# A change to a kernel

A Trainium2 kernel in Tile for eight cores. Each change is traced through the code before it is run; then its result is given, and at the end why.

## The inputs

From the reference program:

~~~python
D_MODEL = 1024
BATCH = 1
SEQ = 128
DEPTH = 2
DEC_BATCH = 1
DEC_SEQ = 512
PAST_LEN = 128
GRID_W = 64
FNET_GROUPS = 4
FNET_GDIM = 64
FNET_WIDTH = FNET_GROUPS * FNET_GDIM
RET_HEADS = 6
RET_DK = 64
RET_DV = 64
HG_HEADS = 6
HG_DK = 64
HG_DV = 64
RET_WIDTH = RET_HEADS * RET_DV
HG_WIDTH = HG_HEADS * HG_DV
MIX_WIDTH = FNET_WIDTH + RET_WIDTH + HG_WIDTH
IN_SIZES = (FNET_WIDTH,
            RET_HEADS * RET_DK, RET_HEADS * RET_DK, RET_WIDTH, RET_WIDTH,
            HG_HEADS * HG_DK, HG_HEADS * HG_DK, HG_HEADS * HG_DK, HG_WIDTH, HG_WIDTH)
IN_WIDTH = sum(IN_SIZES)
D_FF = -(-(8 * D_MODEL) // (3 * 256)) * 256
CHUNK = 64
ROPE_BASE = 10000.0
LN_EPS = 1e-5
N_MOD = 6
ALPHA = (2 * DEPTH) ** 0.25
BETA = (8 * DEPTH) ** -0.25
kernel_name = "hybrid_fnet_retnet_hgrn2_diffusion_step"
_drawn_inputs = setup_float32
def setup_float32(seed: int = 0) -> dict:
    key = jax.random.key(0)
    ks = jax.random.split(key, 17)
    f32 = jnp.float32
    def nrm(k, shape, s):
        return s * jax.random.normal(k, shape, f32)
    base_decay = np.log(-np.log(1.0 - 2.0 ** (-5.0 - np.arange(RET_HEADS))))
    return {
        "x_prompt": nrm(ks[0], (BATCH, SEQ, D_MODEL), 1.0),
        "x_sample": nrm(ks[1], (DEC_BATCH, DEC_SEQ, D_MODEL), 1.0),
        "c": nrm(ks[2], (DEC_BATCH, D_MODEL), 1.0),
        "state_ret": nrm(ks[3], (DEC_BATCH, DEPTH, 2, RET_HEADS, RET_DK, RET_DV), 0.5),
        "state_hgrn": nrm(ks[4], (DEC_BATCH, DEPTH, 2, HG_HEADS, HG_DK, HG_DV), 0.5),
        "c_ctx": nrm(ks[5], (D_MODEL,), 1.0),
        "w_mod": nrm(ks[6], (DEPTH, D_MODEL, N_MOD * D_MODEL), 0.5 * D_MODEL ** -0.5),
        "b_mod": nrm(ks[7], (DEPTH, N_MOD * D_MODEL), 0.02),
        "w_in": nrm(ks[8], (DEPTH, D_MODEL, IN_WIDTH), D_MODEL ** -0.5),
        "w_out": nrm(ks[9], (DEPTH, MIX_WIDTH, D_MODEL), BETA * MIX_WIDTH ** -0.5),
        "ret_log_decay": jnp.asarray(base_decay, f32) + nrm(ks[10], (DEPTH, 2, RET_HEADS), 0.05),
        "hg_lower_bound": nrm(ks[11], (2, DEPTH, HG_HEADS * HG_DK), 1.0),
        "ln_g": 1.0 + nrm(ks[12], (DEPTH, 2, D_MODEL), 0.02),
        "ln_b": nrm(ks[13], (DEPTH, 2, D_MODEL), 0.02),
        "w_gate": nrm(ks[14], (DEPTH, D_MODEL, D_FF), D_MODEL ** -0.5),
        "w_up": nrm(ks[15], (DEPTH, D_MODEL, D_FF), D_MODEL ** -0.5),
        "w_down": nrm(ks[16], (DEPTH, D_FF, D_MODEL), BETA * D_FF ** -0.5),
    }
def setup_float32(seed=0):
    import zlib
    import numpy as np
    out = dict(_drawn_inputs(seed))
    spreads = {}
    factors = {'state_ret': 7.103, 'state_hgrn': 169.257}
    for name, (base, spread) in spreads.items():
        noise = np.random.default_rng([zlib.crc32(name.encode()), seed]).standard_normal(out[name].shape)
        drawn = base * np.exp(spread * noise) if base else spread * noise
        out[name] = __import__('jax').numpy.asarray(drawn.astype(out[name].dtype))
    for name, factor in factors.items():
        out[name] = (out[name] * factor).astype(out[name].dtype)
    return out
def setup_inputs():
    return {k: jnp.asarray(v).astype(jnp.bfloat16) for k, v in setup_float32(0).items()}
~~~

## The kernel

This version passes the check below. Parts that the changes do not touch are left out, as marked.

~~~python
import numpy as np
import ml_dtypes
import concourse.bass as bass
from concourse import mybir
BF = mybir.dt.bfloat16
F32 = mybir.dt.float32
U8 = mybir.dt.uint8
AF = mybir.ActivationFunctionType
ALU = mybir.AluOpType
NBF = ml_dtypes.bfloat16
EIGHT = ("core_a", "core_b", "hbm")
ALPHA = float(4.0 ** 0.25)
EPS = 1e-5
CLAMP = -40.0
NL = 7
def input_shard_spec():
    return {
        "w_gate": (None, None, EIGHT),
        "w_up": (None, None, EIGHT),
    }
def _constants():
    c = {}
# ... lines 23 to 59 left out
    ang = np.concatenate([np.tile(inv[:, None] * (pos // 64)[None], (2, 1)), np.tile(inv[:, None] * (pos % 64)[None], (2, 1))], 0)
# ... lines 61 to 71 left out
        cp = (r % 4) * 16 + np.arange(16)
# ... lines 73 to 78 left out
def kernel(tc, ins, outs):
    nc = tc.nc
    G = [list(range(8))]
    V, S, P, PE = nc.vector, nc.scalar, nc.gpsimd, nc.tensor
# ... lines 83 to 87 left out
    with ExitStack() as es:
        cp = es.enter_context(tc.sbuf_pool(name="const", bufs=1))
        wp = es.enter_context(tc.sbuf_pool(name="wts", bufs=1))
        ap = es.enter_context(tc.sbuf_pool(name="act", bufs=1))
        rp = es.enter_context(tc.sbuf_pool(name="rot", bufs=2))
        pp = es.enter_context(tc.psum_pool(name="pp", bufs=2))
        sg = es.enter_context(tc.psum_pool(name="sg", bufs=4))
        def raw(pool, tag, cols, name):
            return pool.tile([128, cols], BF, name=name, tag=tag)[:, :]
        def k3(a, k):
            return a.rearrange("p (k t) -> p k t", k=k)
        def dbl(name):
            return pp.tile([128, 1024], F32, name=name, tag="pp")
        def sgl(name, dt=F32):
            return sg.tile([128, 512 if dt == F32 else 1024], dt, name=name, tag="sg")
        def mm(out, lhsT, rhs, first, last):
            PE.matmul(out, lhsT, rhs, start=first, stop=last)
        sva = cp.tile([16, 128], BF, name="sva")
        svl = cp.tile([64, 128], BF, name="svl")
        svb = cp.tile([96, 128], BF, name="svb")
# ... lines 108 to 113 left out
        def const(name, shape, dt, arr, eng=None):
            tl = cp.tile(shape, dt, name=name)
            npdt = NBF if dt == BF else np.uint8
            src = nc.inline_tensor(np.ascontiguousarray(arr.reshape(128, -1)).astype(npdt), name="ct_" + name)
            dst = tl[:] if len(shape) == 2 else tl[:].rearrange("p a b -> p (a b)") if len(shape) == 3 else tl[:].rearrange("p a b c -> p (a b c)")
            (eng or nc.sync).dma_start(out=dst, in_=src[:, :])
            return tl
# ... lines 121 to 123 left out
        def load_wm(l, lo, hi):
            nt = (hi - lo) // 8
            for h in range(0, nt, 2):
                o = 16 * lo + 128 * h
                nc.sync.dma_start(out=wmod[l][:, :, o:o + 256], in_=ins["w_mod"][l, :, bass.ds(pid * (128 * nt) + 128 * (lo + h), 256)].rearrange("(k p) n -> p k n", p=128))
        load_wm(0, 0, 16)
        lgb = cp.tile([128, 4], BF, name="lgb")
        hl = cp.tile([128, 2], BF, name="hl")
        nc.sync.dma_start(out=svb[:], in_=ins["b_mod"][:, :].rearrange("l (k p) -> (l k) p", p=128))
        def load_win(l, gate=None):
            wt = k3(raw(wp, "wt", 4096, f"wt{l}"), 8)
            wv = wp.tile([128, 8, 192], BF, name=f"wv{l}", tag="wv")
            wu = wp.tile([128, 8, 128], BF, name=f"wu{l}", tag="wu")
# ... lines 137 to 140 left out
            W = ins["w_in"]
            off = {"rq": 256, "rk": 640, "rv": 1024, "rg": 1408, "hq": 1792, "hff": 2176, "hfb": 2560, "hi": 2944, "hg": 3328}
            def ld(dst, base):
                nc.sync.dma_start(out=dst, in_=W[l, :, bass.ds(hd * 64 + base, 64)].rearrange("(k p) n -> p k n", p=128))
# ... lines 145 to 154 left out
            for h in range(2):
                nc.sync.dma_start(out=wu[:, :, 64 * h:64 * h + 64], in_=W[l, :, bass.ds(g0 + 128 * h, 64)].rearrange("(k p) n -> p k n", p=128))
            return wt, wv, wu
        win = [load_win(0)]
        nc.sync.dma_start(out=lgb[:], in_=ins["ret_log_decay"][:, :, bass.ds(hd, 1)].rearrange("l a o -> o (l a)").to_broadcast([128, 4]))
        xo = raw(ap, "hallp", 1024, "xo")[0:80, :]
        nc.sync.dma_start(out=xo[0:16, :], in_=ins["x_prompt"][0, bass.ds(pid * 16, 16), :])
        nc.sync.dma_start(out=xo[16:80, :], in_=ins["x_sample"][0, bass.ds(pid * 64, 64), :])
        mfc = const("mf", [128, NL, 128], BF, con["mf"])
        mbc = const("mb", [128, NL, 128], BF, con["mb"])
        tri = const("tri", [128, 5, 128], BF, con["tri"])
        nc.sync.dma_start(out=svl[0:32, :], in_=ins["ln_g"][:, :, :].rearrange("l a (k p) -> (l a k) p", p=128))
        nc.sync.dma_start(out=svl[32:64, :], in_=ins["ln_b"][:, :, :].rearrange("l a (k p) -> (l a k) p", p=128))
        for d in range(2):
            nc.sync.dma_start(out=hl[64 * d:64 * d + 64, :], in_=ins["hg_lower_bound"][d, :, bass.ds(hd * 64, 64)].rearrange("l p -> p l"))
        mask = const("mask", [128, NL, 128], U8, con["mask"])
        rope = const("rope", [128, 2, 640], BF, con["rope"])
        hmask = const("hmask", [128, NL, 128], BF, con["hmask"])
        wdft = cp.tile([128, 64], BF, name="wdft")
        wdd = nc.inline_tensor(con["wdft"].astype(NBF), name="ct_wdft")
        nc.sync.dma_start(out=wdft[:], in_=wdd[bass.ds(pid, 1), :, :].rearrange("o p n -> (o p) n"))
        s0 = []
        for l in range(2):
            tl = cp.tile([128, 2, 64], BF, name=f"s0_{l}")
            for d in range(2):
                nc.sync.dma_start(out=tl[64 * d:64 * d + 64, 0, :], in_=ins["state_ret"][0, l, d, bass.ds(hd, 1), :, :].rearrange("o d v -> (o d) v"))
                nc.sync.dma_start(out=tl[64 * d:64 * d + 64, 1, :], in_=ins["state_hgrn"][0, l, d, bass.ds(hd, 1), :, :].rearrange("o d v -> (o d) v"))
            s0.append(tl)
        d128 = const("d128", [128, 2, 128], BF, con["d128"])
        d512 = const("d512", [128, 4, 2, 512], BF, con["d512"])
        load_wm(0, 16, 48)
        load_wm(1, 0, 48)
        def load_wo(l):
            wo = k3(raw(wp, "wo", 8192, "wo"), 8)
            W = ins["w_out"]
            nc.sync.dma_start(out=wo[0:64, 0:6, :], in_=W[l, 256:640, :].rearrange("(r p) n -> p r n", p=64))
            nc.sync.dma_start(out=wo[64:128, 0:6, :], in_=W[l, 640:1024, :].rearrange("(r p) n -> p r n", p=64))
            nc.sync.dma_start(out=wo[:, 6:8, :], in_=W[l, 0:256, :].rearrange("(h p) n -> p h n", p=128))
            return wo
        def load_gu(l):
            gu = raw(wp, "gu", 6144, "gu")
            wg, wu = k3(gu[:, 0:2816], 8), k3(gu[:, 2816:5632], 8)
            nc.sync.dma_start(out=wg, in_=ins["w_gate"][l].rearrange("(k p) n -> p k n", p=128))
            nc.sync.dma_start(out=wu, in_=ins["w_up"][l].rearrange("(k p) n -> p k n", p=128))
            return wg, wu
        def load_wd(l):
            wd = raw(wp, "wd", 24576, "wd").rearrange("p (f r n) -> p f r n", f=3, r=8)
            src = ins["w_down"][l].rearrange("(r f) n -> f r n", f=352)
            for ft in range(3):
                n = 128 if ft < 2 else 96
                for rr in range(0, 8, 2):
                    nc.sync.dma_start(out=wd[0:n, ft, rr:rr + 2, :], in_=src[ft * 128:ft * 128 + n, rr:rr + 2, :])
            return wd
        epst = cp.tile([128, 1], F32, name="epst")
        V.memset(epst[:], EPS)
        ms = tc.manual_schedule(engines={mybir.EngineType.PE, mybir.EngineType.Activation, mybir.EngineType.DVE})
        ms.__enter__()
        pre = wp.tile([128, 8192], BF, name="pre", tag="wo")[:, :].bitcast(F32)
# ... lines 213 to 215 left out
        deq = cp.tile([128, 896], BF, name="deq")[:, :]
        V.tensor_scalar(dpos, it, 0.0, None, op0=ALU.max)
        V.tensor_scalar(dneg, it, -1.0, 0.0, op0=ALU.mult, op1=ALU.max)
        V.tensor_scalar(deq, it, 0.0, None, op0=ALU.is_equal)
# ... lines 220 to 223 left out
        csv = cp.tile([128, 16], F32, name="csv")
        V.tensor_copy(csv[:], pst[:, 0:16])
        svT = cp.tile([128, 64], F32, name="svT")
        bT = cp.tile([128, 2, 48], F32, name="bT")
        def silu_parts(dst, gc, e, shape_l):
            S.activation(e, gc, AF.Exp, scale=-1.0)
            S.activation(e, e, AF.Ln, bias=1.0)
            S.activation(dst, e, AF.Exp, scale=-1.0)
        cc16 = cp.tile([128, 16], F32, name="cc16")
        ce = cp.tile([128, 16], F32, name="ce")
        csg = cp.tile([128, 16], F32, name="csg")
        cT = cp.tile([128, 2, 8], BF, name="cT")
# ... lines 236 to 238 left out
        mods = []
        def bias_table():
            pst = sgl("svbT", BF)
            PE.transpose(pst[:, 0:96], svb[:, :], IDN[0:96, 0:96])
            V.tensor_copy(bT[:].rearrange("p l c -> p (l c)"), pst[:, 0:96])
            for o in (8, 32):
                V.tensor_scalar(bT[:, :, o:o + 8], bT[:, :, o:o + 8], 1.0, None, op0=ALU.add)
        def ln_params():
            pst = sgl("svlT", BF)
            PE.transpose(pst[:, 0:64], svl[:, :], IDN[0:64, 0:64])
            V.tensor_copy(svT[:], pst[:, 0:64])
        def mod_send(l, lo, hi):
# ... lines 251 to 255 left out
            mine = cp.tile([128, 2 * nt], F32, name=f"modm{l}_{nt}")
            S.copy(mine[:], ps[:, 0:2 * nt])
            allm = cp.tile([128, 8, 2 * nt], F32, name=f"moda{l}_{nt}")
# ... lines 259 to 262 left out
        def mod_finish(l, lo, hi, allm):
            V.tensor_tensor(mods[l][:, lo:hi, :], allm[:].rearrange("p r (i c) -> p (r i) c", c=2), bT[:, l, lo:hi].rearrange("p (r o) -> p r o", o=1).to_broadcast([128, hi - lo, 2]), op=ALU.add)
        def modulation(l, lo, hi):
            mod_finish(l, lo, hi, mod_send(l, lo, hi))
        def expand(name, src2, tag):
            tl = cp.tile([128, 8, 80], BF, name=name, tag=tag)
            for c, (a, b) in enumerate(((0, 16), (16, 80))):
                S.copy(tl[:, :, a:b], src2(c).to_broadcast([128, 8, b - a]))
            return tl
        def mod_table(l, chunk):
            return expand(f"mt{chunk}_{l}", lambda c: mods[l][:, 8 * chunk:8 * chunk + 8, c:c + 1], f"mt{chunk}")
        def ln_table(base, l, a):
            o = base + 16 * l + 8 * a
            return expand(f"lt{base}{a}_{l}", lambda c: svT[:, o:o + 8].rearrange("p (k o) -> p k o", o=1), f"lt{base}{a}")
        def tables_a(l):
            return dict(g1=mod_table(l, 2), ga=ln_table(0, l, 0), ba=ln_table(32, l, 0), sh2=mod_table(l, 3), sc2=mod_table(l, 4))
        def tables_b(l):
            return dict(g2=mod_table(l, 5), gc=ln_table(0, l, 1), bc=ln_table(32, l, 1))
        mods = [cp.tile([128, 48, 2], F32, name=f"mods{l}") for l in range(2)]
        st = ap.tile([128, 5, 2, 6], F32, name="bnst")
        mv = ap.tile([128, 5, 2], F32, name="bnmv")
        rs5 = ap.tile([128, 2, 5], F32, name="rs5")
        def norm(b):
            V.scalar_tensor_tensor(rs5[:, 1, b:b + 1], mv[:, b, 0:1], -1.0, rs5[:, 0, b:b + 1], op0=ALU.mult, op1=ALU.mult)
            if b in (2, 4):
                V.tensor_scalar(xs[:, b, :], xs[:, b, :], rs5[:, 0, b:b + 1], rs5[:, 1, b:b + 1], op0=ALU.mult, op1=ALU.add)
            else:
                S.activation(xs[:, b, :], xs[:, b, :], AF.Identity, scale=rs5[:, 0, b:b + 1], bias=rs5[:, 1, b:b + 1])
        allm0 = None
        for b in range(5):
            for q in range(2):
                V.bn_stats(st[:, b, q, :], xs[:, b, 512 * q:512 * q + 512])
            V.bn_aggr(mv[:, b, :], st[:, b, :, :].rearrange("p a b -> p (a b)"))
            S.activation(rs5[:, 0, b:b + 1], mv[:, b, 1:2], AF.Ln, bias=epst[:])
            S.activation(rs5[:, 0, b:b + 1], rs5[:, 0, b:b + 1], AF.Exp, scale=-0.5)
            if b > 0:
                norm(b - 1)
            if b == 1:
                allm0 = mod_send(0, 0, 16)
        norm(4)
        bias_table()
        mod_finish(0, 0, 16, allm0)
        zm = cp.tile([128, 1], F32, name="zm")
        hT0 = k3(raw(ap, "D", 5120, "hT0"), 8)
        for k in range(8):
            ps = sgl("xT", BF)
            for b in range(5):
                PE.transpose(ps[:, 128 * b:128 * b + 128], xs[:, b, 128 * k:128 * k + 128], IDN)
            for c, (a, b) in ((1, (0, 512)), (0, (512, 640))):
                if k in (1, 4, 6):
                    S.activation(hT0[:, k, a:b], ps[:, a:b], AF.Identity, scale=mods[0][:, 8 + k, c:c + 1], bias=mods[0][:, k, c:c + 1])
                else:
                    V.tensor_scalar(hT0[:, k, a:b], ps[:, a:b], mods[0][:, 8 + k, c:c + 1], mods[0][:, k, c:c + 1], op0=ALU.mult, op1=ALU.add)
        V.tensor_scalar(zm[:], mods[0][:, 0:1, 0], 0.0, None, op0=ALU.mult)
        ms.__exit__(None, None, None)
        ip = ap.tile([128, 1], F32, name="ip")
        P.iota(ip[:], [[0, 1]], base=0, channel_multiplier=1, allow_small_or_imprecise_dtypes=True)
        lg = cp.tile([128, 4], F32, name="lg")
        lg5 = cp.tile([128, 4], F32, name="lg5")
        lgn = cp.tile([128, 4], F32, name="lgn")
        lg127 = cp.tile([128, 4], F32, name="lg127")
        T = [cp.tile([128, 896], BF, name=f"T{l}") for l in range(2)]
        XF = [cp.tile([64, 512], BF, name=f"XF{l}") for l in range(2)]
        XB = [cp.tile([64, 512], BF, name=f"XB{l}") for l in range(2)]
        ZT = [cp.tile([128, 2], F32, name=f"Z{l}") for l in range(2)]
        hm = cp.tile([128, 1], F32, name="hm")
        he = cp.tile([128, 2], F32, name="he")
        lb = cp.tile([128, 1], F32, name="lb")
        oml = cp.tile([128, 1], F32, name="oml")
        def decay_tables(l):
            f, b = 2 * l, 2 * l + 1
            if l == 0:
                S.activation(lg[:], lgb[:], AF.Exp, bias=zm[:])
                V.tensor_scalar(lg[:], lg[:], -1.0, None, op0=ALU.mult)
                V.tensor_scalar(lg5[:], lg[:], 513.0, None, op0=ALU.mult)
                V.tensor_scalar(lgn[:], lg[:], -1.0, None, op0=ALU.mult)
                V.tensor_scalar(lg127[:], lg[:], 127.0, None, op0=ALU.mult)
            else:
                V.scalar_tensor_tensor(hm[:], hl[:, 0:1], zm[:], hl[:, 1:2], op0=ALU.add, op1=ALU.max)
                V.tensor_scalar(he[:], hl[:], hm[:], None, op0=ALU.subtract)
                S.activation(he[:], he[:], AF.Exp)
                V.tensor_tensor(hm[:], he[:, 0:1], he[:, 1:2], op=ALU.add)
                V.reciprocal(hm[:], hm[:])
                V.tensor_tensor(lb[:], he[:, 1:2], hm[:], op=ALU.mult)
                V.tensor_tensor(oml[:], he[:, 0:1], hm[:], op=ALU.mult)
            xx = pre[:, 2688:3584]
            V.tensor_scalar(xx, dpos, lg[:, f:f + 1], None, op0=ALU.mult)
            V.scalar_tensor_tensor(xx, dneg, lg[:, b:b + 1], xx, op0=ALU.mult, op1=ALU.add)
            S.activation(T[l][:], xx, AF.Exp)
            P.tensor_tensor(T[l][:], T[l][:], deq, op=ALU.add)
            S.activation(XF[l][:], i512, AF.Exp, scale=lg[0:64, f:f + 1])
            S.activation(XB[l][:], i512, AF.Exp, scale=lgn[0:64, b:b + 1], bias=lg5[0:64, b:b + 1])
            S.activation(ZT[l][:, 0:1], ip[:], AF.Exp, scale=lgn[:, f:f + 1], bias=lg127[:, f:f + 1])
            S.activation(ZT[l][:, 1:2], ip[:], AF.Exp, scale=lg[:, b:b + 1])
        qz = []
        for l in range(NL + 2):
            z = cp.tile([128, 512], BF, name=f"qz{l}")
            P.memset(z[:], 0.0)
            qz.append(z)
        zer = cp.tile([128, 320], BF, name="zer")
        P.memset(zer[:], 0.0)
        ysb = cp.tile([128, 5, 2, 48], BF, name="ysb")
        P.memset(ysb[:], 0.0)
        stsrc = cp.tile([128, 2, 2, 64], BF, name="stsrc")
        def wv_dft(l):
            wt, wv, wu = win[l]
            wuT = k3(raw(ap, "hallp", 1024, "wuT"), 8)
            ps = sgl("wuTp", BF)
            for k in range(8):
                PE.transpose(ps[:, 128 * k:128 * k + 128], wu[:, k, :], IDN)
            S.copy(wuT[:].rearrange("p k t -> p (k t)"), ps[:, :])
            ps = sgl("wyp")
            for k in range(8):
                mm(ps[:, 64 * k:64 * k + 64], wuT[:, k, :], wdft[:, :], True, True)
            S.copy(wv[:, :, 128:192], ps[:, :].rearrange("p (k t) -> p k t", k=8))
        def owner_x():
            ps = sgl("xoT", BF)
            for k in range(8):
                PE.transpose(ps[:, 80 * k:80 * k + 80], xo[:, 128 * k:128 * k + 128], IDN[0:80, 0:80])
            xT = ap.tile([128, 8, 80], BF, name="xT", tag="xr0")
            V.tensor_copy(xT[:], ps[:, 0:640].rearrange("p (k t) -> p k t", k=8))
            return xT
        def keep_warm(src, n, w=512):
            ps = sgl("warm")
            for _ in range(n):
                mm(ps[:, 0:w], IDN, src, True, True)
        xcnt = [0]
        def lnorm(y, fill=0):
            ps, ps2 = sgl("mu"), sgl("ex2")
            sq = k3(raw(rp, "E", 640, "sq"), 8)
            V.tensor_tensor(sq, y, y, op=ALU.mult)
            for k in range(8):
                mm(ps[:, 0:80], ONE, y[:, k, :], k == 0, k == 7)
            yc = k3(raw(rp, "K", 640, "yc"), 8)
            m2 = rp.tile([128, 80], F32, name="m2", tag="m2")
            rstd = rp.tile([128, 80], BF, name="rstd", tag="rstd")
# ... lines 399 to 404 left out
            V.tensor_scalar(m2[:], m2[:], 0.0, None, op0=ALU.max)
            S.activation(m2[:], m2[:], AF.Ln, bias=epst[:])
            S.activation(rstd[:], m2[:], AF.Exp, scale=-0.5)
            yn = k3(raw(rp, "K", 640, "yn"), 8)
            V.tensor_tensor(yn, yc, rstd[:].rearrange("p (o t) -> p o t", o=1).to_broadcast([128, 8, 80]), op=ALU.mult)
            return yn
        def prescale(x):
            xa = k3(raw(ap, "sgg", 640, "xa"), 8)
            S.mul(xa, x[:], ALPHA)
            return xa
        def residual(ps, gtab, xa, gt, bt):
            psv = ps[:, :].rearrange("p (h z) -> p h z", h=2)[:, :, 0:320]
            y = raw(rp, "E", 640, "y")
            t = raw(rp, "K", 640, "yt")
            V.tensor_tensor(t.rearrange("p (h z) -> p h z", h=2), psv, gtab[:].rearrange("p (h m) t -> p h (m t)", h=2), op=ALU.mult)
            V.tensor_tensor(k3(y, 8), k3(t, 8), xa, op=ALU.add)
            yn = lnorm(k3(y, 8), 12)
            xcnt[0] += 1
            xn = ap.tile([128, 8, 80], BF, name="xn", tag=f"xr{xcnt[0] % 2}")
            V.tensor_tensor(yn, yn, gt[:], op=ALU.mult)
            V.tensor_tensor(xn[:], yn, bt[:], op=ALU.add)
            return xn
        def modulate_ag(x, sct, sht, name):
            yn = lnorm(x[:], 19)
            h = k3(raw(rp, "E", 640, "hmod"), 8)
            V.tensor_tensor(yn, yn, sct[:], op=ALU.mult)
            V.tensor_tensor(h[:], yn, sht[:], op=ALU.add)
            hb_ = raw(ap, "D", 5120, name + "s")
            hasl = [k3(hb_[:, 2048 * i:2048 * i + 2048], 4) for i in range(2)]
            hap = k3(raw(ap, "hallp", 1024, name + "p"), 8)
            with tc.collective(replica_groups=G, shared_outs=[hasl[0], hasl[1], hap[:]], sems=3) as cc:
                n0 = cc.remote_dma_broadcast_einops(hasl[0], h[:, 0:4, 16:80], remote_sem=cc.sems[0], repeat="R p k t -> S p k (R t)")
                n1 = cc.remote_dma_broadcast_einops(hasl[1], h[:, 4:8, 16:80], remote_sem=cc.sems[1], repeat="R p k t -> S p k (R t)")
                n2 = cc.remote_dma_broadcast_einops(hap[:], h[:, :, 0:16], remote_sem=cc.sems[2], repeat="R p k t -> S p k (R t)")
                cc.wait_inc(cc.sems[0], n0, acquire=[hasl[0]])
                cc.wait_inc(cc.sems[1], n1, acquire=[hasl[1]])
                cc.wait_inc(cc.sems[2], n2, acquire=[hap[:]])
            has = lambda k: hasl[k // 4][:, k % 4, :]
            return has, (lambda k: hap[:, k, :]), (lambda k, b: has(k)[:, 128 * b:128 * b + 128] if b < 4 else hap[:, k, :])
        hsel = (lambda k: hT0[:, k, 0:512]), (lambda k: hT0[:, k, 512:640]), (lambda k, b: hT0[:, k, 128 * b:128 * b + 128])
        def owner_view(tl):
            return tl[:, :, 16:80], tl[:, :, 0:16]
        ta, tb, xT = None, None, None
        for l in range(2):
            wt, wv, wu = win[l]
            hs, hp, hb = hsel
            def load_ffn():
                gu = raw(wp, "gu", 6144, "gu")
                wd = raw(wp, "wd", 24576, "wd").rearrange("p (f r n) -> p f r n", f=3, r=8)
                wg, wup = k3(gu[:, 0:2816], 8), k3(gu[:, 2816:5632], 8)
                if l == 1:
                    S.copy(gu[0:1, 0:5632].rearrange("p (a b) -> p a b", a=2)[:, :, 0:1], hp(0)[0:1, 0:2].rearrange("p (a b) -> p a b", b=1))
                    S.copy(wd[0:1, :, :, :].rearrange("p f r n -> p (f r) n")[:, :, 0:1], hp(0)[0:1, 0:24].rearrange("p (a b) -> p a b", b=1))
                nc.sync.dma_start(out=wg, in_=ins["w_gate"][l].rearrange("(k p) n -> p k n", p=128))
                nc.sync.dma_start(out=wup, in_=ins["w_up"][l].rearrange("(k p) n -> p k n", p=128))
                src = ins["w_down"][l].rearrange("(r f) n -> f r n", f=352)
                for ft in range(3):
                    n = 128 if ft < 2 else 96
                    for rr in range(8):
                        nc.sync.dma_start(out=wd[0:n, ft, rr:rr + 1, :], in_=src[ft * 128:ft * 128 + n, rr:rr + 1, :])
                return wg, wup, wd
            wo = load_wo(l)
            if l == 1:
                wg, wup, wd = load_ffn()
            def f32t(name, tag=None):
                return raw(ap, tag or name, 1280, name).bitcast(F32)
            def bft(name, tag=None):
                return raw(ap, tag or name, 640, name)
            def proj(tile_i):
                ps = dbl(f"pj{tile_i}")
                for k in range(8):
                    mm(ps[:, 0:512], wt[:, k, 128 * tile_i:128 * tile_i + 128], hs(k), k == 0, k == 7)
                for k in range(8):
                    mm(ps[:, 512:640], wt[:, k, 128 * tile_i:128 * tile_i + 128], hp(k), k == 0, k == 7)
                return ps
            ps = proj(2)
            fc, u, L1 = f32t("fc"), f32t("u"), f32t("L1")
            V.tensor_scalar(fc, ps[:, 0:640], CLAMP, None, op0=ALU.max)
            S.activation(u, fc, AF.Exp, scale=-1.0)
            S.activation(L1, u, AF.Ln, bias=1.0)
            kk = bft("kk")
            if l == 0:
                nlf = bft("nlf", "ta")
                V.tensor_copy(nlf, L1)
            else:
                nlf = bft("nlf", "ta")
                S.activation(u, u, AF.Ln, bias=1.0, scale=lb[:])
                V.tensor_tensor(nlf, L1, u, op=ALU.subtract)
            S.activation(wt[:, :, 192:256], wt[:, :, 128:192], AF.Identity, bias=zm[:])
            ps1 = proj(1)
            V.tensor_tensor(fc, fc, L1, op=ALU.add)
            S.activation(kk, fc, AF.Exp, scale=-1.0)
            if l == 1:
                V.tensor_scalar(kk, kk, oml[:], None, op0=ALU.mult)
            pst = sgl("nlT", BF)
            for b in range(5):
                PE.transpose(pst[:, 128 * b:128 * b + 128], nlf[:, 128 * b:128 * b + 128], IDN)
            nlT = k3(bft("nlT"), 5)
            S.copy(nlT.rearrange("p b c -> p (b c)"), pst[:, 0:640])
            gq, sgm, qq = bft("gq", "tb"), bft("sgm", "tc"), bft("qq")
            e1 = raw(rp, "F", 1280, "e1").bitcast(F32)
            V.tensor_scalar(gq, ps1[:, 0:640], CLAMP, None, op0=ALU.max)
            silu_parts(sgm, gq, e1, None)
            V.tensor_tensor(qq, gq, sgm, op=ALU.mult)
            aa = raw(ap, "A", 5760, "aa")
            ah, arf = aa[:, 0:2688], aa[:, 2688:4864]
            ahd = ah[:, 0:2560].rearrange("p (b x) -> p b x", x=640)[:, :, 0:128]
            ahp = ah[:, 2560:2688]
            EXS, INP, INS, EXP, ALLM = (tri[:, i, :] for i in range(5))
            vsb = k3(bft("vsb"), 5)
            box = {}
            def values():
                for b0, nb in ((0, 2), (2, 2), (4, 1)):
                    ps = sgl("vp")
                    for b in range(nb):
                        for k in range(8):
                            mm(ps[:, 192 * b:192 * b + 192], hb(k, b0 + b), wv[:, k, :], k == 0, k == 7)
                    pv = ps[:, 0:192 * nb].rearrange("p (b n) -> p b n", b=nb)
                    S.copy(vsb[:, b0:b0 + nb, :], pv[:, :, 0:128])
                    for cs in range(2):
                        S.copy(ysb[:, b0:b0 + nb, cs, :].rearrange("p b (h x) -> p b h x", h=3)[:, :, 0:3:2, :], pv[:, :, 128 + 32 * cs:160 + 32 * cs].rearrange("p b (h x) -> p b h x", h=2))
            def rope_qk():
                ps = proj(0)
                qk, t1, t2 = bft("qk", "ta"), bft("t1", "tb"), bft("t2", "tc")
                S.copy(qk, ps[:, 0:640])
                ps = dbl("rot")
                mm(ps[:, 0:512], ROT, qk[:, 0:512], True, True)
                mm(ps[:, 512:640], ROT, qk[:, 512:640], True, True)
                P.tensor_tensor(t1, qk, rope[:, 0, :], op=ALU.mult)
                V.tensor_tensor(t2, ps[:, 0:640], rope[:, 1, :], op=ALU.mult)
                box["qr"] = qr = bft("qr")[0:64, :]
                box["kr"] = kr = bft("kr")[0:64, :]
                V.tensor_tensor(qr, t1[0:64, :], t2[0:64, :], op=ALU.add)
                V.tensor_tensor(kr, t1[64:128, :], t2[64:128, :], op=ALU.add)
                box["qs0"] = qs0 = bft("qs0")[:, 0:512]
                P.tensor_tensor(qs0[0:64, :], qr[:, 0:512], XF[l][:], op=ALU.mult)
                P.tensor_tensor(qs0[64:128, :], qr[:, 0:512], XB[l][:], op=ALU.mult)
            def gates():
                ps = proj(3)
                box["gg"] = gg = bft("gg")
                sgg = bft("sgg", "sgg")
                V.tensor_scalar(gg, ps[:, 0:640], CLAMP, None, op0=ALU.max)
                silu_parts(sgg, gg, raw(rp, "F", 1280, "e2").bitcast(F32), None)
                V.tensor_tensor(gg, gg, sgg, op=ALU.mult)
            def ret_scores(jbs):
                qr, kr = box["qr"], box["kr"]
                for jb in jbs:
                    ps = sgl("rs")
                    if jb < 4:
                        mm(ps[:, :], kr[:, 128 * jb:128 * jb + 128], qr[:, 0:512], True, True)
                        V.tensor_tensor(arf[:, 512 * jb:512 * jb + 512], ps[:, :], T[l][:, 384 - 128 * jb:896 - 128 * jb], op=ALU.mult)
                    else:
                        mm(ps[:, 0:128], kr[:, 512:640], qr[:, 512:640], True, True)
                        V.tensor_tensor(arf[:, 2048:2176], ps[:, 0:128], T[l][:, 384:512], op=ALU.mult)
            def ret_out():
                box["o"] = o = dbl("o")
                mm(o[0:64, 0:512], s0[l][:, 0, :], box["qs0"], True, False)
                for jb in range(4):
                    mm(o[0:64, 0:512], vsb[:, jb, 0:64], arf[:, 512 * jb:512 * jb + 512], False, jb == 3)
                mm(o[0:64, 512:640], vsb[:, 4, 0:64], arf[:, 2048:2176], True, True)
            def fnet():
                psF = dbl("F")
                for jb in range(4):
                    for cs in range(2):
                        mm(psF[0:48, 0:512], ysb[:, jb, cs, :], d512[:, jb, cs, :], jb == 0 and cs == 0, jb == 3 and cs == 1)
                for cs in range(2):
                    mm(psF[0:48, 512:640], ysb[:, 4, cs, :], d128[:, cs, :], cs == 0, cs == 1)
                box["fsrc"] = fsrc = raw(ap, "L1", 1280, "fsrc")[0:16, :].rearrange("p (h s t) -> p h s t", h=2, s=8)
                for h in range(2):
                    S.copy(fsrc[:, h, :, 16:80], psF[32 * h:32 * h + 16, 0:512].rearrange("p (s t) -> p s t", s=8))
                    S.copy(fsrc[:, h, :, 0:16], psF[32 * h:32 * h + 16, 512:640].rearrange("p (s t) -> p s t", s=8))
            def level_q(Q, E, s):
                w3 = lambda a: a.rearrange("p (b h s) -> p b h s", h=2, s=s)
                V.tensor_tensor(w3(Q[0:64, :])[:, :, 1, :], w3(qq[0:64, 0:512])[:, :, 1, :], w3(E[0:64, :])[:, :, 1, :], op=ALU.mult)
                V.tensor_tensor(w3(Q[64:128, :])[:, :, 0, :], w3(qq[64:128, 0:512])[:, :, 0, :], w3(E[64:128, :])[:, :, 0, :], op=ALU.mult)
            def lev_a(lev):
                psD = sgl("D")
                for b in range(4):
                    mm(psD[0:64, 128 * b:128 * b + 128], nlT[:, b, 0:64], mfc[:, lev, :], True, True)
                    mm(psD[64:128, 128 * b:128 * b + 128], nlT[:, b, 64:128], mbc[:, lev, :], True, True)
                E = rp.tile([128, 512], BF, name="E", tag="E")
                K = rp.tile([128, 512], BF, name="K", tag="K")
                S.activation(E[:], psD[:, :], AF.Exp)
                (V if lev in (6, 1, 3, 5) else P).tensor_tensor(K[:], kk[:, 0:512], E[:], op=ALU.mult)
                level_q(qz[lev], E, 1 << lev)
                box[lev] = K
            def lev_b(lev):
                K = box[lev]
                psS = sgl("S")
                for b in range(4):
                    mm(psS[:, 128 * b:128 * b + 128], K[:, 128 * b:128 * b + 128], qz[lev][:, 128 * b:128 * b + 128], True, True)
                sv4 = psS[:, :].rearrange("p (b t) -> p b t", b=4)
                if lev == NL - 1:
                    S.copy(ahd, sv4)
                else:
                    V.copy_predicated(ahd, mask[:, lev:lev + 1, :].to_broadcast([128, 4, 128]), sv4)
            def diag():
                psS = sgl("S")
                for b in range(4):
                    mm(psS[:, 128 * b:128 * b + 128], kk[:, 128 * b:128 * b + 128], qq[:, 128 * b:128 * b + 128], True, True)
                V.copy_predicated(ahd, mask[:, NL - 1:NL, :].to_broadcast([128, 4, 128]), psS[:, :].rearrange("p (b t) -> p b t", b=4))
            def lev_a7():
                psD = sgl("D")
                for b in range(4):
                    mm(psD[0:64, 128 * b:128 * b + 128], nlT[:, b, 0:64], EXS if b in (0, 2) else INP, True, True)
                    mm(psD[64:128, 128 * b:128 * b + 128], nlT[:, b, 64:128], EXP if b in (1, 3) else INS, True, True)
                E = rp.tile([128, 512], BF, name="E", tag="E")
                K = rp.tile([128, 512], BF, name="K", tag="K")
                S.activation(E[:], psD[:, :], AF.Exp)
                P.tensor_tensor(K[:], kk[:, 0:512], E[:], op=ALU.mult)
                level_q(qz[7], E, 128)
                box[7] = K
            def lev_b7():
                K = box[7]
                psS = sgl("S")
                for jb in range(4):
                    mm(psS[:, 128 * jb:128 * jb + 128], K[:, 128 * jb:128 * jb + 128], qz[7][:, 128 * (jb ^ 1):128 * (jb ^ 1) + 128], True, True)
                for h in range(2):
                    S.copy(ah[:, 1024 * h + 256 * h + 128:1024 * h + 256 * h + 128 + 768].rearrange("p (j x) -> p j x", x=384)[:, :, 0:128], psS[:, 256 * h:256 * h + 256].rearrange("p (j x) -> p j x", j=2))
            def lev_a8():
# ... lines 625 to 633 left out
                E = rp.tile([128, 512], BF, name="E", tag="E")
                K = rp.tile([128, 512], BF, name="K", tag="K")
# ... lines 636 to 639 left out
            def lev_b8():
                K = box[8]
                for j2 in range(2):
                    i0 = 256 if j2 == 0 else 0
                    psS = sgl("S")
                    for j in range(2):
                        jb = 2 * j2 + j
                        mm(psS[:, 256 * j:256 * j + 256], K[:, 128 * jb:128 * jb + 128], qz[8][:, i0:i0 + 256], True, True)
                    S.copy(ah[:, 1024 * j2:1024 * j2 + 1024].rearrange("p (j i) -> p j i", j=2)[:, :, i0:i0 + 256], psS[:, :].rearrange("p (j i) -> p j i", j=2))
            def initial():
                psD = sgl("D")
                for b in range(4):
# ... lines 652 to 656 left out
                    for i, (bb, m) in enumerate(bw):
                        mm(psD[64:128, co], nlT[:, bb, 64:128], m, i == 0, i == len(bw) - 1)
                E = rp.tile([128, 512], BF, name="E", tag="E")
                S.activation(E[:], psD[:, :], AF.Exp)
                box["Q0"] = Q = rp.tile([128, 512], BF, name="Q", tag="K")
                V.tensor_tensor(Q[:], qq[:, 0:512], E[:], op=ALU.mult)
            def prompt_decay():
                psD = dbl("Dp")
                for lev in range(8):
                    co = slice(128 * lev, 128 * lev + 128)
                    mm(psD[0:64, co], nlT[:, 4, 0:64], mfc[:, lev, :] if lev < 7 else EXS, True, True)
                    mm(psD[64:128, co], nlT[:, 4, 64:128], mbc[:, lev, :] if lev < 7 else EXP, True, True)
                E = raw(ap, "u", 1280, "Ep")[:, 0:1024]
                S.activation(E, psD[:, :], AF.Exp)
                box["Kp"] = K = raw(ap, "hallp", 1024, "Kp")
                box["Qp"] = Q = aa[:, 4864:5760]
                V.tensor_tensor(k3(Q, 7), hmask[:], qq[:, 512:640].rearrange("p (o t) -> p o t", o=1).to_broadcast([128, 7, 128]), op=ALU.mult)
                V.tensor_tensor(k3(K, 8), k3(E, 8), kk[:, 512:640].rearrange("p (o t) -> p o t", o=1).to_broadcast([128, 8, 128]), op=ALU.mult)
                V.tensor_tensor(Q, Q, E[:, 0:896], op=ALU.mult)
            def prompt_scores():
                K, Q = box["Kp"], box["Qp"]
                psS = dbl("Sp")
                for lev in range(7):
                    mm(psS[:, 128 * lev:128 * lev + 128], K[:, 128 * lev:128 * lev + 128], Q[:, 128 * lev:128 * lev + 128], True, True)
                mm(psS[:, 896:1024], kk[:, 512:640], qq[:, 512:640], True, True)
                S.copy(ahp, psS[:, 768:896])
                for lev in list(range(6)) + [7]:
                    V.copy_predicated(ahp, mask[:, min(lev, 6), :], psS[:, 128 * lev:128 * lev + 128])
            def prompt_states():
                K, kr = box["Kp"], box["kr"]
                pst = sgl("kfT", BF)
                PE.transpose(pst[:, 0:128], K[:, 896:1024], IDN)
                PE.transpose(pst[:, 128:192], kr[:, 512:640], IDN[0:64, 0:64])
                kf = ap.tile([128, 2, 128], BF, name="kf")
                S.copy(kf[:, 1, :], pst[:, 0:128])
                for d in range(2):
                    V.tensor_scalar(kf[:, 0, 64 * d:64 * d + 64], pst[:, 128:192], ZT[l][:, d:d + 1], None, op0=ALU.mult)
                ps = sgl("fst")
                mm(ps[:, 0:64], kf[:, 0, :], vsb[:, 4, 0:64], True, True)
                mm(ps[:, 64:128], kf[:, 1, :], vsb[:, 4, 64:128], True, True)
                S.copy(stsrc[:, l, :, :].rearrange("p a v -> p (a v)"), ps[:, 0:128])
            lev_a(6)
            if l == 0:
                xT = owner_x()
                wv_dft(0)
            values()
            if l == 0:
                decay_tables(0)
                ln_params()
            lev_a(0)
            lev_b(6)
            rope_qk()
            lev_a(1)
            lev_b(0)
            gates()
            if l == 0:
                modulation(0, 16, 48)
                modulation(1, 0, 48)
                decay_tables(1)
            lev_a(2)
            lev_b(1)
            prompt_decay()
            keep_warm(qz[2][:], 6)
            lev_a(3)
            lev_b(2)
            lev_a(4)
            keep_warm(qz[3][:], 6)
            lev_b(3)
            ret_scores((0, 1))
            prompt_scores()
            lev_a(5)
            lev_b(4)
            ret_scores((2, 3, 4))
            lev_a7()
            lev_b(5)
            diag()
            lev_a8()
            lev_b7()
            ret_out()
            initial()
            lev_b8()
            fnet()
            o, gg = box["o"], box["gg"]
            mm(o[64:128, 512:640], vsb[:, 4, 64:128], ahp, True, True)
            mm(o[64:128, 0:512], s0[l][:, 1, :], box["Q0"][:], True, False)
            for jb in range(4):
                mm(o[64:128, 0:512], vsb[:, jb, 64:128], ah[:, 512 * jb:512 * jb + 512], False, jb == 3)
            ob = bft("ob", "tb")
            S.copy(ob, o[:, 0:640])
            oc = dbl("oc")
            mm(oc[:, 0:512], CMAT, ob[:, 0:512], True, True)
# ... lines 748 to 754 left out
            og = f32t("og", "fc")
            V.tensor_tensor(og, oc[:, 0:640], gg, op=ALU.mult)
            S.activation(rst, var[:, 0:640], AF.Ln, bias=epst[:])
            S.activation(rst, rst, AF.Exp, scale=-0.5)
            msrc = k3(bft("msrc"), 8)
            ms, mp = owner_view(msrc)
            k8 = lambda a: a.rearrange("p (s t) -> p s t", s=8)
            V.tensor_tensor(ms, k8(rst[:, 0:512]), k8(og[:, 0:512]), op=ALU.mult)
            V.tensor_tensor(mp, k8(rst[:, 512:640]), k8(og[:, 512:640]), op=ALU.mult)
            fsrc = box["fsrc"]
            mall = k3(bft("mall", "qr"), 8)
            fall = ap.tile([128, 2, 80], BF, name="fall")
            with tc.collective(replica_groups=G, shared_outs=[mall[:], fall[:]], sems=2) as cc:
                n = cc.remote_dma_broadcast_einops(fall[:], fsrc, remote_sem=cc.sems[1], rearrange="R p h S f -> S (R p) h f")
                cc.wait_inc(cc.sems[1], n, acquire=[fall[:]])
                n = cc.remote_dma_broadcast_einops(mall[:], msrc, remote_sem=cc.sems[0], rearrange="R p S f -> S p R f")
                cc.wait_inc(cc.sems[0], n, acquire=[mall[:]])
            keep_warm(osq[:, 0:512], 16)
            prompt_states()
            if l == 0:
                wg, wup, wd = load_ffn()
                ta, tb = tables_a(0), tables_b(0)
            ps = dbl("wo")
            for m in range(8):
                oo = 512 * (m // 4) + 80 * (m % 4)
                for k in [6, 7, 0, 1, 2, 3, 4, 5]:
                    rhs = mall[:, k, :] if k < 6 else fall[:, k - 6, :]
                    mm(ps[:, oo:oo + 80], wo[:, k, 128 * m:128 * m + 128], rhs, k == 6, k == 5)
            keep_warm(mall[:].rearrange("p k t -> p (k t)")[:, 0:480], 6, 480)
            x1 = residual(ps, ta["g1"], prescale(xT), ta["ga"], ta["ba"])
            hs2, hp2, _ = modulate_ag(x1, ta["sc2"], ta["sh2"], "hall")
            if l == 0:
                ta = tables_a(1)
                sh1, sc1 = mod_table(1, 0), mod_table(1, 1)
                win.append(load_win(1, hp2(0)[0:1, :]))
            else:
                stall = k3(raw(wp, "wt", 4096, "stall")[:, 0:2048], 8)
                with tc.collective(replica_groups=G, shared_outs=[stall[:]], sems=1) as cc:
                    n = cc.remote_dma_broadcast_einops(stall[:], stsrc[:].rearrange("p l a v -> p (l a v)"), remote_sem=cc.sems[0], repeat="R p f -> S p R f")
                    cc.wait_inc(cc.sems[0], n, acquire=[stall[:]])
                for ll in range(2):
                    for a in range(2):
                        for d in range(2):
                            nc.sync.dma_start(out=outs[2 + a][0, ll, d, :, :, :].rearrange("h d v -> d h v"), in_=stall[64 * d:64 * d + 64, 0:6, 128 * ll + 64 * a:128 * ll + 64 * a + 64])
            hall3 = [k3(bft(f"hd{i}", tg), 8) for i, tg in enumerate(("nlT", "vsb", "msrc"))]
            hsrc = [k3(bft(f"hs{i}", tg), 8) for i, tg in enumerate(("kk", "qq", "gg"))]
            V.memset(hsrc[2], 0.0)
            for ft in range(3):
                n_ = 128 if ft < 2 else 96
                pg, pu = dbl("pg"), dbl("pu")
                for w, pt in ((wg, pg), (wup, pu)):
                    for k in range(8):
                        mm(pt[0:n_, 0:512], w[:, k, 128 * ft:128 * ft + n_], hs2(k), k == 0, k == 7)
                    for k in range(8):
                        mm(pt[0:n_, 512:640], w[:, k, 128 * ft:128 * ft + n_], hp2(k), k == 0, k == 7)
                gc = raw(rp, "E", 640, "gc")
                ge = raw(rp, "F", 1280, "ge").bitcast(F32)
                gs = raw(rp, "K", 640, "gs")
                V.tensor_scalar(gc[0:n_, :], pg[0:n_, 0:640], CLAMP, None, op0=ALU.max)
                silu_parts(gs[0:n_, :], gc[0:n_, :], ge[0:n_, :], None)
                V.tensor_tensor(gc[0:n_, :], gc[0:n_, :], pu[0:n_, 0:640], op=ALU.mult)
                hsm, hpr = owner_view(hsrc[ft][0:n_, :, :])
                V.tensor_tensor(hsm, gc[0:n_, 0:512].rearrange("p (s t) -> p s t", s=8), gs[0:n_, 0:512].rearrange("p (s t) -> p s t", s=8), op=ALU.mult)
                V.tensor_tensor(hpr, gc[0:n_, 512:640].rearrange("p (s t) -> p s t", s=8), gs[0:n_, 512:640].rearrange("p (s t) -> p s t", s=8), op=ALU.mult)
                with tc.collective(replica_groups=G, shared_outs=[hall3[ft][:]], sems=1) as cc:
                    n = cc.remote_dma_broadcast_einops(hall3[ft][:], hsrc[ft][:], remote_sem=cc.sems[0], rearrange="R p S f -> S p R f")
                    cc.wait_inc(cc.sems[0], n, acquire=[hall3[ft][:]])
            if l == 0:
                wv_dft(1)
# ... lines 824 to 849 left out
~~~

## The check

Each version is built for the chip and then run in the instruction-level simulator with its race detector on. The run must end, and the outputs must be finite and agree with the reference within bounds. A version can fail by a data race, a semaphore race, a deadlock, NaN or inf, wrong values, a read of memory that it has not written, or a refusal by the build. The simulator fills memory that was never written with NaN and refuses most reads of bytes that still belong to an earlier tile. Tile gives a tile its slot at its first write; tiles of one tag take their slots in the order in which the code first writes them, while other ready work may be reordered; a deadlock over slots is found when the kernel is built.

## Change 1, to the kernel above

~~~diff
--- before.py
+++ after.py
@@ -184,8 +184,11 @@
         d512 = const("d512", [128, 4, 2, 512], BF, con["d512"])
         load_wm(0, 16, 48)
         load_wm(1, 0, 48)
-        def load_wo(l):
+        def load_wo(l, gate=None):
             wo = k3(raw(wp, "wo", 8192, "wo"), 8)
+            if gate is not None:
+                S.copy(wo[0:1, :, 0:1], gate.rearrange("p (a b) -> p a b", b=1))
+                S.copy(wo[64:65, :, 0:1], gate.rearrange("p (a b) -> p a b", b=1))
             W = ins["w_out"]
             nc.sync.dma_start(out=wo[0:64, 0:6, :], in_=W[l, 256:640, :].rearrange("(r p) n -> p r n", p=64))
             nc.sync.dma_start(out=wo[64:128, 0:6, :], in_=W[l, 640:1024, :].rearrange("(r p) n -> p r n", p=64))
@@ -303,6 +306,8 @@
         bias_table()
         mod_finish(0, 0, 16, allm0)
         zm = cp.tile([128, 1], F32, name="zm")
+        zm2 = cp.tile([128, 1], F32, name="zm2")
+        zm3 = cp.tile([128, 1], F32, name="zm3")
         hT0 = k3(raw(ap, "D", 5120, "hT0"), 8)
         for k in range(8):
             ps = sgl("xT", BF)
@@ -332,12 +337,14 @@
         def decay_tables(l):
             f, b = 2 * l, 2 * l + 1
             if l == 0:
-                S.activation(lg[:], lgb[:], AF.Exp, bias=zm[:])
+                S.activation(lg[:], lgb[:], AF.Exp, bias=zm2[:])
                 V.tensor_scalar(lg[:], lg[:], -1.0, None, op0=ALU.mult)
                 V.tensor_scalar(lg5[:], lg[:], 513.0, None, op0=ALU.mult)
                 V.tensor_scalar(lgn[:], lg[:], -1.0, None, op0=ALU.mult)
                 V.tensor_scalar(lg127[:], lg[:], 127.0, None, op0=ALU.mult)
             else:
+                V.tensor_scalar(lg[:], lg[:], zm3[:], None, op0=ALU.add)
+                V.tensor_scalar(lgn[:], lgn[:], zm3[:], None, op0=ALU.add)
                 V.scalar_tensor_tensor(hm[:], hl[:, 0:1], zm[:], hl[:, 1:2], op0=ALU.add, op1=ALU.max)
                 V.tensor_scalar(he[:], hl[:], hm[:], None, op0=ALU.subtract)
                 S.activation(he[:], he[:], AF.Exp)
@@ -366,7 +373,7 @@
         stsrc = cp.tile([128, 2, 2, 64], BF, name="stsrc")
         def wv_dft(l):
             wt, wv, wu = win[l]
-            wuT = k3(raw(ap, "hallp", 1024, "wuT"), 8)
+            wuT = k3(raw(rp, "F", 1280, "wuT")[:, 0:1024], 8)
             ps = sgl("wuTp", BF)
             for k in range(8):
                 PE.transpose(ps[:, 128 * k:128 * k + 128], wu[:, k, :], IDN)
@@ -445,6 +452,7 @@
         def owner_view(tl):
             return tl[:, :, 16:80], tl[:, :, 0:16]
         ta, tb, xT = None, None, None
+        wv_dft(0)
         for l in range(2):
             wt, wv, wu = win[l]
             hs, hp, hb = hsel
@@ -452,20 +460,28 @@
                 gu = raw(wp, "gu", 6144, "gu")
                 wd = raw(wp, "wd", 24576, "wd").rearrange("p (f r n) -> p f r n", f=3, r=8)
                 wg, wup = k3(gu[:, 0:2816], 8), k3(gu[:, 2816:5632], 8)
-                if l == 1:
-                    S.copy(gu[0:1, 0:5632].rearrange("p (a b) -> p a b", a=2)[:, :, 0:1], hp(0)[0:1, 0:2].rearrange("p (a b) -> p a b", b=1))
-                    S.copy(wd[0:1, :, :, :].rearrange("p f r n -> p (f r) n")[:, :, 0:1], hp(0)[0:1, 0:24].rearrange("p (a b) -> p a b", b=1))
+                gate = hp(0)[0:1, 0:8] if l == 1 else mods[1][0:1, 40:48, 0]
+                g8 = lambda n: gate[:, 0:n].rearrange("p (a b) -> p a b", b=1)
+                S.copy(gu[0:1, 0:5632].rearrange("p (a b) -> p a b", a=2)[:, :, 0:1], g8(2))
+                S.copy(wd[0:1, 0, :, 0:1], g8(8))
                 nc.sync.dma_start(out=wg, in_=ins["w_gate"][l].rearrange("(k p) n -> p k n", p=128))
                 nc.sync.dma_start(out=wup, in_=ins["w_up"][l].rearrange("(k p) n -> p k n", p=128))
+                load_wd_part(wd, 0, None)
+                return wg, wup, wd
+            def load_wd_part(wd, ft, gate):
+                n = 128 if ft < 2 else 96
+                if gate is not None:
+                    S.copy(wd[0:1, ft, :, 0:1], gate.rearrange("p (a b) -> p a b", b=1))
                 src = ins["w_down"][l].rearrange("(r f) n -> f r n", f=352)
-                for ft in range(3):
-                    n = 128 if ft < 2 else 96
-                    for rr in range(8):
-                        nc.sync.dma_start(out=wd[0:n, ft, rr:rr + 1, :], in_=src[ft * 128:ft * 128 + n, rr:rr + 1, :])
-                return wg, wup, wd
-            wo = load_wo(l)
-            if l == 1:
+                for rr in range(8):
+                    nc.sync.dma_start(out=wd[0:n, ft, rr:rr + 1, :], in_=src[ft * 128:ft * 128 + n, rr:rr + 1, :])
+            if l == 0:
+                wo = load_wo(0)
+            else:
                 wg, wup, wd = load_ffn()
+                for ft in (1, 2):
+                    load_wd_part(wd, ft, hp(0)[0:1, 0:8])
+                wo = load_wo(1, hp(0)[0:1, 0:8])
             def f32t(name, tag=None):
                 return raw(ap, tag or name, 1280, name).bitcast(F32)
             def bft(name, tag=None):
@@ -481,15 +497,18 @@
             fc, u, L1 = f32t("fc"), f32t("u"), f32t("L1")
             V.tensor_scalar(fc, ps[:, 0:640], CLAMP, None, op0=ALU.max)
             S.activation(u, fc, AF.Exp, scale=-1.0)
-            S.activation(L1, u, AF.Ln, bias=1.0)
             kk = bft("kk")
+            if l == 1:
+                S.activation(L1, u, AF.Ln, bias=1.0)
             if l == 0:
                 nlf = bft("nlf", "ta")
-                V.tensor_copy(nlf, L1)
+                S.activation(nlf, u, AF.Ln, bias=1.0)
             else:
                 nlf = bft("nlf", "ta")
                 S.activation(u, u, AF.Ln, bias=1.0, scale=lb[:])
                 V.tensor_tensor(nlf, L1, u, op=ALU.subtract)
+            if l == 0:
+                S.activation(L1, u, AF.Ln, bias=1.0)
             S.activation(wt[:, :, 192:256], wt[:, :, 128:192], AF.Identity, bias=zm[:])
             ps1 = proj(1)
             V.tensor_tensor(fc, fc, L1, op=ALU.add)
@@ -696,13 +715,10 @@
                 mm(ps[:, 64:128], kf[:, 1, :], vsb[:, 4, 64:128], True, True)
                 S.copy(stsrc[:, l, :, :].rearrange("p a v -> p (a v)"), ps[:, 0:128])
             lev_a(6)
-            if l == 0:
-                xT = owner_x()
-                wv_dft(0)
             values()
             if l == 0:
+                V.tensor_scalar(zm2[:], nlT[:, 0, 0:1], 0.0, None, op0=ALU.mult)
                 decay_tables(0)
-                ln_params()
             lev_a(0)
             lev_b(6)
             rope_qk()
@@ -712,6 +728,7 @@
             if l == 0:
                 modulation(0, 16, 48)
                 modulation(1, 0, 48)
+                V.tensor_scalar(zm3[:], box["gg"][:, 0:1], 0.0, None, op0=ALU.mult)
                 decay_tables(1)
             lev_a(2)
             lev_b(1)
@@ -722,6 +739,9 @@
             lev_a(4)
             keep_warm(qz[3][:], 6)
             lev_b(3)
+            if l == 0:
+                ln_params()
+                xT = owner_x()
             ret_scores((0, 1))
             prompt_scores()
             lev_a(5)
@@ -773,6 +793,8 @@
             prompt_states()
             if l == 0:
                 wg, wup, wd = load_ffn()
+                for ft in (1, 2):
+                    load_wd_part(wd, ft, mall[0:1, 0, 0:8])
                 ta, tb = tables_a(0), tables_b(0)
             ps = dbl("wo")
             for m in range(8):
~~~

### Trace

**Step 1. The diff, hunk by hunk.**
- `load_wo` gains `gate`: two ACT copies into `wo[0:1, :, 0:1]` and `wo[64:65, :, 0:1]` (tag "wo").
- `zm2`, `zm3`: two [128, 1] F32 tiles in `cp`.
- `decay_tables`: layer 0 takes bias `zm2`; layer 1 first adds `zm3` to `lg` and `lgn` in place.
- `wv_dft`: `wuT` moves from ap tag "hallp" to rp tag "F" (1280 columns, 1024 used).
- `wv_dft(0)` moves ahead of the layer loop.
- `load_ffn`: gated in both layers; `wd` split into `load_wd_part`; `load_wo(1)` follows it.
- `nlf` in layer 0 comes from its own Ln, and `L1` is computed afterwards.
- `owner_x` and `ln_params` move after `lev_b(3)`; `zm2` and `zm3` get their writers.
- `wd` parts 1 and 2 in layer 0 are gated by `mall[0:1, 0, 0:8]`.

**Step 2. The gate in `load_wo(1)`.** The source is `hp(0)[0:1, 0:8]`, rearranged to [1, 8, 1]. The destination `wo[0:1, :, 0:1]` on a [128, 8, 1024] view is [1, 8, 1]. Shapes agree. The second copy reads partition 0 and writes partition 64, both quadrant starts; the kernel already moves partitions this way on ACT in `S.copy(fsrc[:, h, :, 16:80], psF[32 * h:32 * h + 16, ...])`. Could a gate value survive in the weights? Row 0, k 0..5 is covered by the DMA into `wo[0:64, 0:6, :]`; row 64, k 0..5 by `wo[64:128, 0:6, :]`; k 6, 7 of both rows by `wo[:, 6:8, :]`. Tile orders these same-tile writes, so all sixteen elements are replaced.

**Step 3. `zm2` and `zm3`: who writes them first?** `V.tensor_scalar(zm2[:], nlT[:, 0, 0:1], 0.0, ...)` stands directly before `decay_tables(0)`, and `nlT` was filled by `S.copy` before `lev_a(6)`. `nlT[:, 0, 0:1]` is [128, 1] and finite, since `fc` is clamped at -40. `zm3` comes from `box["gg"][:, 0:1]`, set in `gates()`, before `decay_tables(1)`. Both products are plus or minus zero. The layer 1 call adds zero to `lg` and `lgn`; the readers of layer 0 precede it and Tile tracks that write-after-read. A [128, 1] F32 pointer scalar is legal on VectorE. Values are unchanged.

**Step 4. `wuT` in tag "F".** `raw(rp, "F", 1280, "wuT")[:, 0:1024]` splits into [128, 8, 128]; no slot grows, as `e1` already has 1280 columns. There are two slots. First writes run `wuT`, `e1`, `e2`, three `ge`, `wuT` of layer 1. The third, `e2`, needs the slot of `wuT` or of `e1`; `wuT`'s is freed by its eight "wyp" matmuls, which read only `wuT` and `wdft`. No later tile is needed by an earlier one, so the rotation moves.

**Step 5. `wv_dft(0)` before the loop.** It reads `win[0]`, `wdft` and `IDN`, all loaded earlier in the code, and writes `wv[:, :, 128:192]`, read by `values()` later. Its sg tiles "wuTp" and "wyp" come ahead of "nlT"; they wait for nothing in the loop. `ms.__exit__` has already run, so the manual order does not apply. Part of `load_win` is left out and is not guessed at.

**Step 6. Tag "hallp", one slot.** `xo` is written by DMA and its only printed reader is `owner_x`, now after `lev_b(3)`. But `prompt_decay()` first writes `Kp` in the same tag, after `lev_b(1)`. Does `Kp` destroy `xo`, or does it deadlock?

A release depends on all accessors of its tile, so `Kp`'s write is held until the eight transposes of `owner_x` have run. No overwrite.

For a cycle, `owner_x` would need something behind `Kp`. Its "xoT" takes an sg slot in order after these tiles: warm (`qz[2]`), D(3), S(2), D(4), warm (`qz[3]`), S(3), "svlT". D is released by `S.activation(E...)`; S by `copy_predicated` into `ahd`; warm needs no reader. The K factors come from `kk` and `E`, and `qz` from `qq` and `E`. None reads `Kp`. "Dp" is read into `E` of tag "u", which does not wait for `Kp`. `Qp` occupies `aa[:, 4864:5760]`, clear of `ahd` in columns 0..2560, and its product reads `E`, not `Kp`. `Kp`'s first readers are `prompt_scores`, after `owner_x`.

If DVE kept strict code order, the `Kp` product would stand ahead of `level_q(qz[3], ...)`, which `lev_b(3)` needs. Outside the manual block, ready work passes an instruction that has no slot yet. The kernel already shows this shape: `load_wo(0)` first writes tag "wo" before `decay_tables(0)` and `(1)`, which still use `pre` in that slot. There is no dependency cycle here.

**Step 7. The moved `owner_x` and `ln_params`.** `xT` is next used in `prescale(xT)`, and `svT` in `tables_a(0)`; both come much later. `xT` sits in "xr0" and the first `residual` writes "xr1". No read precedes its writer.

**Step 8. `load_ffn` and `load_wd_part`.** `load_wd_part` is defined after `load_ffn` but before either call, so the name is bound. In layer 0 the gate is `mods[1][0:1, 40:48, 0]`, [1, 8] with step 2, written by `modulation(1, 0, 48)` over 0..47. `gu` elements 0 and 2816 are the first elements of `wg` and `wup`, covered by their DMAs. `wd[0:1, 0, :, 0:1]` is [1, 8, 1], covered by the eight DMAs rr 0..7 of ft 0. For ft 1 (128 rows) and ft 2 (96 rows) row 0 is covered likewise. In layer 0 the gate `mall[0:1, 0, 0:8]` is read after `cc.wait_inc(... acquire=[mall[:]])`. In layer 1 `hp(0)` is `hap` of tag "hallp"; its extra ACT readers wait on "gu", "wd" and "wo", whose layer 0 readers do not depend on layer 1's `Kp`. These waits run one way.

**Step 9. `nlf` and `L1`.** In layer 0 `u` is not altered between the two Ln instructions, so `nlf` is the same Ln rounded to bf16 and `L1` is still written before `V.tensor_tensor(fc, fc, L1, op=ALU.add)`. Layer 1 keeps `L1` before the overwrite of `u`. Numerically equal.

**Step 10. Weighing.** No fault was found. `_constants`, `initial`, `lev_a8`, `lnorm`, `load_win` and `mod_send` are partly left out, and the verdict rests on the printed lines. SBUF growth is two small tiles. The riskiest new access is `Kp`'s first write in the slot still held by `xo`; it closes with `PE.transpose(ps[:, 80 * k:80 * k + 80], xo[:, ...])`, which needs nothing that `Kp` produces. The remaining risk is a slot deadlock there. The forecast is a pass.

Verdict before the run: it passes the check (chance of passing: 82 in 100).

### Result

The version passed the check.

## Why change 1 passed

A near version deadlocked:

~~~text
concourse.bass_interp.DeadlockException: Deadlock detected!
Tile wuT_395 (needed by I-405, InstTensorCopy from kernel.py::380) is waiting for a slot of tag 'hallp' of pool 'act' (bufs=1); all of that tag's slots are held by xo_147.
Tile wo_416 (needed by I-417, InstDMACopy from kernel.py::193) is waiting for a slot of tag 'wo' (without tag= or offset=, a tile's tag is its name) of pool 'wts' (bufs=1); all of that tag's slots are held by pre_191.
Tile qk_604 (needed by I-607, InstTensorCopy from kernel.py::548) is waiting for a slot of tag 'ta' of pool 'act' (bufs=1); all of that tag's slots are held by nlf_443.
[cut]
~~~

From that version to this one:

~~~diff
--- before.py
+++ after.py
@@ -374,5 +374,5 @@
         def wv_dft(l):
             wt, wv, wu = win[l]
-            wuT = k3(raw(ap, "hallp", 1024, "wuT"), 8)
+            wuT = k3(raw(rp, "F", 1280, "wuT")[:, 0:1024], 8)
             ps = sgl("wuTp", BF)
             for k in range(8):
~~~

The place most easily broken is the slot of tag "hallp" (`bufs=1`). `xo` holds it until the transposes in `owner_x` have run, and `owner_x` now stands after `lev_b(3)`, while `wv_dft(0)` stands before the layer loop.

The near version keeps `wuT` in "hallp". Its message says that `wuT_395` waits for that slot, held by `xo_147`. The copy into `wuT` cannot run, so the "wyp" matmuls that read `wuT` cannot either. "xoT", which would free `xo`, is a later tile of tag "sg"; tiles of one tag are first written in code order, so it stands behind "wyp". The cycle is closed. That "sg" link is likely, since the printed message does not name it, but it fits: `nlf_443` is still held, and its transposes go into "nlT", also behind "wyp".

`k3(raw(rp, "F", 1280, "wuT")[:, 0:1024], 8)` puts `wuT` first among the printed users of a tag with two slots, so nothing holds it back. `Kp` still follows `xo` in "hallp", but nothing up to `owner_x` reads `Kp`. In the kernel before the change `owner_x()` stood directly before `wv_dft(0)`, which freed the slot.

The deciding rule is slot order, as the section "The check" gives it and the message shows it.

On a chip. No chip run of this version is shown, and a pass in the simulator leaves that open.

The trace in hindsight. Step 4 with step 5 decided it: `wuT` is first in tag "F" and its "sg" tiles wait for nothing in the loop. The trace never asked what "hallp" would have done to `wuT`; step 6 studied only `Kp` there, and step 10 called that the riskiest access. The pass settles the doubt about `Kp` as far as the build goes. Step 6's parallel with `load_wo(0)` is a DMA on the sync queue, so it says little about VectorE order. Step 8's "In layer 1 `hp(0)` is `hap` of tag "hallp"" rests on left-out lines, since the reassignment of `hsel` is not printed.

To carry over. When a tile's last reader is moved later in a Tile kernel, check every tile that shares its one-slot tag, and whether that reader's own PSUM tile stands, in its tag's order, behind a tile that needs the slot.
